# A change to a kernel

A Trainium2 kernel in Tile. Each change is traced through the code before it is run; then its result is given, and at the end why.

## The inputs

From the reference program:

~~~python
D_MODEL = 1024
BATCH = 1
SEQ = 1024
DEPTH = 2
CHUNK = 64
N_EVEN = (DEPTH + 1) // 2
N_ODD = DEPTH // 2
MIX_W = D_MODEL
A_HEADS = 8
A_HD = 64
A_W = A_HEADS * A_HD
A_DECAY_R = 32
A_AAA_R = 32
A_MV_R = 32
A_GATE_R = 96
A_COLS = 3 * A_W + A_DECAY_R + A_AAA_R + A_GATE_R
A_SPLITS = (A_W, 2 * A_W, 3 * A_W, 3 * A_W + A_DECAY_R, 3 * A_W + A_DECAY_R + A_AAA_R)
RWKV_LN_EPS = 64e-5
B_W = MIX_W - A_W
B_GROUPS = 8
B_GD = B_W // B_GROUPS
SGU_BLOCK = 128
SGU_LN_EPS = 1e-5
EVEN_COLS = A_COLS + 2 * B_W
C_HEADS = 8
C_HD = 64
C_W = C_HEADS * C_HD
D_HEADS = 4
D_HD = 128
D_W = D_HEADS * D_HD
D_CONV = 4
ODD_COLS = 4 * C_W + 4 * D_W + 2 * D_HEADS
D_FF = 2816
FFN_CONV = 3
NORM_EPS = 1e-6
kernel_name = 'hybrid_rwkv7_gmlp_hgrn2_gdn_trunk'
_first_inputs = setup_inputs
_narrow_inputs = setup_inputs
~~~

The reference program's inputs, by name, type and shape:

~~~text
x: float32 [1, 1024, 1024]
norm_mix_pre: float32 [2, 1024]
norm_mix_post: float32 [2, 1024]
norm_ffn_pre: float32 [2, 1024]
norm_ffn_post: float32 [2, 1024]
ev_w_in: float32 [1, 1024, 2720]
ev_w_out: float32 [1, 1024, 1024]
rwkv_mu: float32 [1, 1696]
rwkv_w0: float32 [1, 512]
rwkv_w_up: float32 [1, 32, 512]
rwkv_a0: float32 [1, 512]
rwkv_a_up: float32 [1, 32, 512]
rwkv_g_up: float32 [1, 96, 512]
rwkv_k_k: float32 [1, 512]
rwkv_k_a: float32 [1, 512]
rwkv_r_k: float32 [1, 8, 64]
rwkv_ln_g: float32 [1, 512]
rwkv_ln_b: float32 [1, 512]
rwkv_vres_down: float32 [0, 1024, 32]
rwkv_vres_up: float32 [0, 32, 512]
rwkv_v0: float32 [0, 512]
sgu_ln_g: float32 [1, 512]
sgu_ln_b: float32 [1, 512]
sgu_w: float32 [1, 8, 128, 128]
sgu_b: float32 [1, 8, 128]
od_w_in: float32 [1, 1024, 4104]
od_w_out: float32 [1, 1024, 1024]
hgrn_lb_logits: float32 [1, 512]
hgrn_norm_g: float32 [1, 512]
gdn_conv_w: float32 [1, 4, 1536]
gdn_a_log: float32 [1, 4]
gdn_dt_bias: float32 [1, 4]
gdn_norm_g: float32 [1, 128]
ffn_w_in: float32 [2, 1024, 5632]
ffn_conv_w: float32 [2, 3, 2816]
ffn_conv_b: float32 [2, 2816]
ffn_w_out: float32 [2, 2816, 1024]
~~~

## The kernel

This version passes the check below. Parts that the changes do not touch are left out, as marked.

~~~python
import bisect
import math
from contextlib import ExitStack
import concourse.bass as bass
import concourse.tile as tile
from concourse import bass_utils, mybir
from concourse.masks import make_identity
F32 = mybir.dt.float32
F32R = mybir.dt.float32r
AF = mybir.ActivationFunctionType
ALU = mybir.AluOpType
AX = mybir.AxisListType
PSUM = bass.MemoryType.PSUM
DRAM = bass.MemoryType.DRAM
P = 128
T = 1024
D = 1024
KT = D // P
TH = 512
NT = T // P
C = 64
NCH = TH // C
DFF = 2816
MFF = DFF // P
A_W = 512
A_COLS = 1696
KAPPA = 0.6065306597126334
I32 = mybir.dt.int32
TICK = 10.24 / 3
SAME = dict(vector=0.127, gpsimd=0.102, scalar=0.143)
EPS = 1e-6
BL = 64 * 65
TABLES = {}
# ... lines 34 to 37 left out
    def __init__(self, plan, name, eng):
        self.plan, self.name, self.eng = plan, name, eng
# ... lines 40 to 58 left out
PACE = 0.8
MARGIN = 1.0
ORDERED = ("tensor", "vector", "scalar", "gpsimd", "sync")
KEEP = ("",)
class Thread:
    def __init__(self, key, urgency, gen, kind=0):
        self.key, self.urgency, self.gen, self.kind = key, urgency, gen, kind
        self.dense = False
        self.piece, self.tiles, self.wake, self.cond, self.child, self.after = 0, 0, 0.0, None, None, ()
def family(key):
    return key[1] if key[0] == "base" else key
def fit_in(iv, t, c):
    i = len(iv)
    while i > 0 and iv[i - 1][1] > t:
        i -= 1
    while i < len(iv) and iv[i][0] < t + c:
        t = max(t, iv[i][1])
        i += 1
    iv.insert(i, (t, t + c))
    if len(iv) > 200:
        del iv[:100]
    return t
class Plan:
# ... lines 82 to 111 left out
    def touch(self, ap, n):
        for _ in range(n):
            self.access(ap, 0.0)
# ... lines 115 to 129 left out
        self.need, self.net, self.more, self.users = {}, {}, {}, {}
# ... lines 131 to 174 left out
                if out.shape[-1] <= 8 and ins[1].tensor.name.startswith("mhalf"):
# ... lines 176 to 192 left out
        def after(last):
            if last is None:
                return alone
            if last[:1] != tile[:1]:
                return alone + 0.094
            if tile:
                if last[1] != tile[1]:
                    return max(m, n) / 1200 + 0.006
                if last[2] != tile[2]:
                    return (m + n) / 1200
            return alone
        return tile, after
    def lag(self, a, b):
        if a == b:
            return 0.0
        if a == "dma":
            return 0.95
        return 0.25 if b == "tensor" else 0.2 if a == "tensor" else 0.165 if b == "gpsimd" else 0.13
    def place(self, eng, method, outs, ins, scaled=False, func=None):
        c = self.cost(eng, method, outs[0], ins, scaled)
        t = 0.0
# ... lines 214 to 229 left out
        def fit(t, c):
            i = len(iv) - 1
            while i > 0 and iv[i][0] >= t + c:
                i -= 1
            while i + 1 < len(iv) and iv[i + 1][0] < max(t, iv[i][1]) + c:
                i += 1
            return i, max(t, iv[i][1])
# ... lines 237 to 242 left out
        i, at = fit(t, c)
# ... lines 244 to 307 left out
    def safe(self, x, threads):
# ... lines 309 to 316 left out
        while wait:
            for k, (ms, y) in wait.items():
                if all(m[0] <= n for m, n in zip(ms, left)) and not any(a in wait for a in y.after) and not (
                        y.child and y.child.key in wait):
                    break
            else:
# ... lines 323 to 331 left out
    def spawn(self, key, gen):
        x = self.cur
        x.child = Thread((key, x.key), 0, gen, 1)
        self.seq += 1
        self.spawned[x.child.key] = x.key, self.seq, x.piece
        self.live.insert(self.live.index(x), x.child)
# ... lines 338 to 364 left out
class Trunk:
    kp, kahead, over, smooth = 4, 2, 1, 1
    def __init__(self, ctx, tc, a, out, past=True):
        if past is True:
            past = forecast(a)
        self.h, self.l = ([[None] * 2 for _ in range(KT)] for _ in range(2))
        self.tc, self.nc, self.a, self.out = tc, Plan(tc.nc, past, tc), a, out
        self.ctx = ctx
    def pool(self, name, bufs=1, space=None, ctx=None):
        kw = {} if space is None else {"space": space}
        return (ctx or self.ctx).enter_context(self.tc.tile_pool(name=name, bufs=bufs, **kw))
    def t(self, name, shape=(P, TH), dt=F32, tag=None):
        n = 1
        for x in shape[1:]:
            n *= x
        if tag is None:
            tag = next((g for g, size in (("S", 129), ("C", 260), ("B", 520)) if n <= size)) if n >= 100 else name
        n = self.nb.get(tag, 4)
        return self.nc.tile(self.tp.tile(list(shape), dt, tag=tag, name=name, bufs=n), tag, n)
    def bank(self, tag):
        n = self.nb[tag]
        return self.nc.tile(self.ps.tile([P, TH], F32, tag=tag, name=tag, bufs=n), tag, n)
    def pst(self):
        return self.bank("m")
    def setup(self):
# ... lines 390 to 394 left out
        self.ps = self.pool("ps", 1, PSUM)
        self.yd = [self.dp.tile([D, TH], F32, name=f"yd{i}") for i in range(2)]
        self.xd = [[self.dp.tile([D, TH], F32, name=f"xd{i}{f}") for f in range(2)] for i in range(3)]
        self.xrows = self.dp.tile([TH, D], F32, name="xrows")
        self.ident = cst.tile([P, P], F32, name="ident")
        make_identity(self.tc.nc, self.ident)
        self.mhalf = cst.tile([P, 8], F32, name="mhalf")
        nc.vector.memset(self.mhalf, -0.5)
        self.blk = cst.tile([P, P], F32, name="blk")
# ... lines 404 to 406 left out
        self.blkm = cst.tile([P, P], F32, name="blkm")
        nc.vector.tensor_scalar(out=self.blkm, in0=self.blk, scalar1=1.0 / 64, scalar2=None, op0=ALU.mult)
        self.ones = cst.tile([P, P], F32, name="ones")
        nc.vector.memset(self.ones, 1.0)
        self.sel = {1: self.ones[:, 0:1], 2: self.blk[:, 63:65]}
        self.cen = cst.tile([P, P], F32, name="cen")
        nc.vector.tensor_tensor(out=self.cen, in0=self.ident, in1=self.blkm, op=ALU.subtract)
        self.m128 = cst.tile([P, P], F32, name="m128")
# ... lines 415 to 420 left out
        self.mpair = cst.tile([P, P], F32, name="mpair")
# ... lines 422 to 424 left out
        self.eye2 = cst.tile([P, 64], F32, name="eye2")
        for b in (0, 64):
            nc.vector.tensor_copy(self.eye2[b:b + 64, :], self.ident[0:64, 0:64])
        self.lm = [cst.tile([P, 64], F32, name=f"lm{j}") for j in range(2)]
        self.ibufs, self.icount = {}, {}
        self.rst = cst.tile([P, NCH, C], F32, name="rst")
        nc.vector.memset(self.rst, 1.0)
        nc.vector.memset(self.rst[:, :, 0:1], 0.0)
        self.col = {}
        self.GT = cst.tile([P, NT, 4, 4], F32, name="GT")
        self.GE = cst.tile([P, 2, NT, 4], F32, name="GE")
        self.zl = cst.tile([P, 16], F32, name="zl")
        self.halo = cst.tile([P, 12, 3], F32, name="halo")
        self.fhalo = cst.tile([P, MFF, 2], F32, name="fhalo")
# ... lines 439 to 441 left out
        def square(name):
            return self.t(name, (64, 128))[:, 0:64]
# ... lines 444 to 463 left out
    def columns(self, part):
        nc, a, cst = self.nc, self.a, self.cst
        rows = []
        def add(names, ap):
            n = 1
            for x in ap.shape:
                n *= x
            rows.append((names, ap.rearrange("r d -> (r d)") if len(ap.shape) > 1 else ap, n // P))
# ... lines 472 to 495 left out
        for gi, g in enumerate(groups):
# ... lines 497 to 502 left out
            ct = cst.tile([P, P], F32, name=f"col{part}{gi}")
# ... lines 504 to 510 left out
        for n, c in (("hng", 0.5), ("gng", 0.5), ("w0", 0.5), ("a0", 0.5)):
            h = cst.tile([P, 8], F32, name="h" + n)
# ... lines 513 to 515 left out
        self.c1mu = cst.tile([P, 12], F32, name="c1mu")
# ... lines 517 to 519 left out
        for nb in (2, 4):
            self.ibufs[nb] = [self.dp.tile([2, 2 * nb, BL], F32, name=f"ir{nb}{i}") for i in range(4)]
# ... lines 522 to 524 left out
    def split(self, hi, lo, src):
        nc = self.nc
        nc.scalar.copy(hi, src)
        nc.vector.tensor_tensor(out=lo, in0=src, in1=hi.bitcast(F32), op=ALU.subtract)
    def wtile(self, tag, dt=F32R, nk=KT, cw=P):
        n = self.nb[tag]
        return self.nc.tile(self.wp.tile([P, nk, cw], dt, tag=tag, name=tag, bufs=n), tag, n)
# ... lines 532 to 536 left out
        def fetch():
            ks = parts[len(raws)]
            raw = self.wtile("wr", F32, len(ks), cw)
            r = r0 + ks[0] * P
            if load:
                load(raw, r, len(ks))
            else:
                nc.sync.dma_start(raw, w[r:r + len(ks) * P, c0:c0 + cw].rearrange("(k p) c -> p k c", p=P))
            raws.append(raw)
# ... lines 546 to 568 left out
    def hx(self, hf):
        return [(self.h[k][hf], self.l[k][hf]) for k in range(KT)]
    def hsplit(self, k, f, src):
        self.h[k][f], self.l[k][f] = self.t("h", dt=F32R), self.t("l", dt=F32R)
        if src is not None:
            self.split(self.h[k][f], self.l[k][f], src)
    def first_loads(self, hf):
        xss = [[self.t("xt") for q in range(2)] for i in range(4)]
        for i in range(4):
            t = hf * 4 + i
            for q in range(2):
                self.nc.sync.dma_start(xss[i][q], self.a["x"][0, t * P:(t + 1) * P, q * TH:(q + 1) * TH])
        return xss
# ... lines 582 to 608 left out
    def first_rows(self, hf, xss):
        nc = self.nc
        for k in range(KT):
            yield [xs[k // 4] for xs in xss]
            ps = self.pst()
            for i in range(4):
                nc.tensor.transpose(ps[:, i * P:(i + 1) * P], xss[i][k // 4][:, (k % 4) * P:(k % 4 + 1) * P], self.ident)
            o = self.t("xo")
            nc.scalar.copy(o, ps)
            nc.sync.dma_start(self.xd[2][hf][k * P:(k + 1) * P], o)
    def square_sum(self, s, x):
        sq = self.t("sq")
        self.nc.scalar.activation(sq, x, AF.Square)
        if s is None:
            return sq
        self.nc.vector.tensor_tensor(out=s, in0=s, in1=sq, op=ALU.add)
        return s
    def inv_rms(self, s):
        ps = yield from self.rsqrt(s, 1, 1.0 / D, EPS)
        rs = self.t("rs")
        self.nc.scalar.copy(rs, ps)
        return rs
    def turned(self, r, c):
        ps = self.pst()
        for i in range(4):
            self.nc.tensor.transpose(ps[:, i * P:(i + 1) * P], r[:, i * P:(i + 1) * P], self.ident)
        o = self.t("xo")
        self.nc.scalar.copy(o, ps)
        self.nc.sync.dma_start(self.xrows[:, c * P:(c + 1) * P].rearrange("(i p) c -> p i c", p=P),
                               o.rearrange("p (i c) -> p i c", i=4))
# ... lines 639 to 642 left out
        def load():
            c = len(xs)
            if c < KT:
                xs.append(self.t("xt"))
                nc.sync.dma_start(xs[c], xin[c * P:(c + 1) * P])
# ... lines 648 to 650 left out
        rs = yield from self.inv_rms(s)
# ... lines 652 to 666 left out
        rs = yield from self.inv_rms(s)
# ... lines 668 to 682 left out
        def load():
            c = len(xs)
            if c < KT:
                xs.append(self.t("xt"))
                nc.sync.dma_start(xs[c], self.xd[0][hf][c * P:(c + 1) * P])
# ... lines 688 to 691 left out
        rs = yield from self.inv_rms(s)
# ... lines 693 to 707 left out
    def last_rows(self, acc):
# ... lines 709 to 711 left out
        def turn(n):
            nonlocal first, banks
            if n % 4 == 0:
                banks = [self.pst() for i in range(4)]
            for i in range(4):
                nc.tensor.transpose(banks[i][:, n % 4 * P:(n % 4 + 1) * P], ya[n][:, i * P:(i + 1) * P], self.ident)
            if n == 3:
                first = [self.t("yq") for i in range(4)]
                for i in range(4):
                    nc.scalar.copy(first[i], banks[i])
# ... lines 722 to 739 left out
        yield xs, s, sq, ya[KT - 1], turn, lambda: (first, banks)
    def last_sum(self, xs, s, sq, ya, turn, parts):
        nc = self.nc
        self.nc.cur.urgency = 0
        yield [s]
        ps = self.pst()
# ... lines 746 to 756 left out
        for q, part in enumerate(parts()):
# ... lines 758 to 813 left out
        at = 0
# ... lines 815 to 845 left out
    def gelu2(self, x, tmp):
        nc = self.nc
        nc.scalar.activation(tmp, x, AF.Square)
        nc.vector.scalar_tensor_tensor(out=tmp, in0=tmp, scalar=1.0 / 0.044715, in1=x, op0=ALU.add, op1=ALU.mult)
        nc.scalar.activation(tmp, tmp, AF.Tanh, scale=0.044715 * (2.0 / math.pi) ** 0.5)
        nc.vector.scalar_tensor_tensor(out=x, in0=tmp, scalar=1.0, in1=x, op0=ALU.add, op1=ALU.mult)
    def inverse_base(self, Ap, nb, res):
        nc = self.nc
        n = 8 * nb
        PT = self.t("iPT", (P, 2, 16, 16))
        Q = PT[0:n, 0]
        nc.gpsimd.memset(Q, 0.0)
        nc.gpsimd.memset(Q.rearrange("p r c -> p (r c)")[:, 0:256:17], 1.0)
        B = self.dp.tile([2, nb, BL], F32, name=f"ib{nb}", bufs=8)
# ... lines 860 to 862 left out
        def blocks(v):
            return v.rearrange("b (k q) -> (b k) q", k=4)[:, 0:1024].rearrange("n (r c) -> n r c", c=64)[:, :, 0:16]
        yield [B]
        N = self.t("iN", (P, 16, 16))
# ... lines 867 to 878 left out
        R = self.ibufs[nb][self.icount[nb] % len(self.ibufs[nb])]
# ... lines 880 to 889 left out
    def inverse(self, Ap, R, nb):
        nc = self.nc
        W = nb * 64
        def each(fn):
            for b in range(nb):
                for r in (0, 64):
                    fn(slice(r, r + 64), b)
        def wide(t):
            return t[:, 0:W].rearrange("p (b c) -> p b c", c=64)
        Pm, Tm = R[:, 0], R[:, 1]
        for j in range(2):
            yield [Ap, Tm]
            ps = self.pst()
            pv = wide(ps)
            T0, P0 = Tm, Pm
            each(lambda s, b: nc.tensor.matmul(pv[s, b], Ap[s, b], T0[s, b], start=True, stop=True))
            U = self.t("iU", (P, nb, 64))
            nc.vector.tensor_tensor(out=U, in0=pv, in1=self.lm[j].unsqueeze(1).to_broadcast([P, nb, 64]), op=ALU.mult)
            yield [U]
            ps = self.pst()
            pp = ps[:, 0:2 * W].rearrange("p (g b c) -> p g b c", g=2, c=64)
            if j == 0:
                each(lambda s, b: nc.tensor.matmul(pp[s, 1, b], P0[s, b], U[s, b], start=True, stop=True))
            each(lambda s, b: nc.tensor.matmul(pp[s, 0, b], U[s, b], P0[s, b], start=True, stop=True))
            if j == 0:
                PT = self.t("iQ", (P, 2, nb, 64))
# ... lines 916 to 920 left out
        return Pm
    def rsqrt(self, x, heads, scale, eps):
        nc = self.nc
        n = x.shape[1] // P
        ps = self.pst()
        for i in range(n):
            nc.tensor.matmul(ps[:, i * heads:(i + 1) * heads], x[:, i * P:(i + 1) * P], self.sel[heads],
                             start=True, stop=True)
        r = self.t("rt", (P, 4))[:, 0:n * heads]
        nc.vector.tensor_scalar(out=r, in0=ps[:, 0:n * heads], scalar1=scale, scalar2=eps, op0=ALU.mult, op1=ALU.add)
        nc.gpsimd.tensor_tensor(out=r, in0=r, in1=self.mhalf[:, 0:n * heads], op=ALU.pow)
        if heads == 1:
            wide = [r[:, i:i + 1].to_broadcast([P, P]) for i in range(n)]
        else:
            rw = self.t("rw", (P, n, P))
            nc.scalar.copy(rw.rearrange("p n (h c) -> p (n h) c", h=heads),
                           r.unsqueeze(2).to_broadcast([P, n * heads, P // heads]))
            wide = [rw[:, i] for i in range(n)]
        yield wide
        ps = self.pst()
        for i in range(n):
            nc.tensor.transpose(ps[:, i * P:(i + 1) * P], wide[i], self.ident)
        return ps[:, 0:n * P]
    def sigmoid(self, out, x, bias=0.0):
        nc = self.nc
        nc.scalar.activation(out, x, AF.Tanh, scale=0.5, bias=bias)
        nc.vector.tensor_scalar(out=out, in0=out, scalar1=0.5, scalar2=0.5, op0=ALU.mult, op1=ALU.add)
    def silu2(self, out, x):
        nc = self.nc
        nc.scalar.activation(out, x, AF.Tanh, scale=0.5)
        nc.vector.scalar_tensor_tensor(out=out, in0=out, scalar=1.0, in1=x, op0=ALU.add, op1=ALU.mult)
    def shifted(self, c0, hf, mu, c1mu, rows, name, i):
        nc = self.nc
        ps = yield from self.dense(self.a["ev_w_in"][0], 0, c0, lambda: (0, hf) in self.ready and self.hx(hf), rows if rows > 64 else P)
        z = self.t(name)
        nc.scalar.activation(z[0:rows], ps[0:rows], AF.Copy, scale=c1mu)
        nc.vector.scalar_tensor_tensor(out=z[0:rows, 1:TH], in0=ps[0:rows, 0:TH - 1], scalar=mu,
                                       in1=z[0:rows, 1:TH], op0=ALU.mult, op1=ALU.add)
        last = self.zl[0:rows, i:i + 1]
# ... lines 960 to 965 left out
    def rwkv_lora(self):
        nc, a = self.nc, self.a
        self.mu2 = mu2 = self.cst.tile([P, 4], F32, name="mu2")
        nc.sync.dma_start(mu2[0:64, 0:1], a["rwkv_mu"][0, 1536:1600].unsqueeze(1))
        nc.sync.dma_start(mu2[0:96, 1:2], a["rwkv_mu"][0, 1600:1696].unsqueeze(1))
        for n, i in ((64, 0), (96, 1)):
            nc.vector.tensor_scalar(out=mu2[0:n, 2 + i:3 + i], in0=mu2[0:n, i:i + 1], scalar1=-1.0, scalar2=1.0,
                                    op0=ALU.mult, op1=ALU.add)
    def rwkv_dense(self, hf):
# ... lines 975 to 985 left out
        for j in range(4):
            yield lambda: not (j > self.started[(0, hf)] + self.ahead)
            zs = []
            for q in range(3):
                m = q * 4 + j
                z = yield from self.shifted(m * P, hf, self.col["mu"][:, m:m + 1], self.c1mu[:, m:m + 1], P, f"z{q}", m)
                zs.append(z)
            self.z[("r", hf, j)] = (zs, L1, L2, wup, gup)
    def rwkv_unit(self, j, u, NC):
        nc = self.nc
        hf, at = divmod(u * NC * C, TH)
        self.started[(0, hf)] = max(self.started[(0, hf)], j)
        zs, L1, L2, wup, gup = self.z[("r", hf, j)]
        I = NC // 2
        W = NC * C
        col = {n: self.col[n][:, j:j + 1] for n in ("k_k", "k_a", "r_k", "ln_g", "ln_b", "hw0", "ha0")}
# ... lines 1002 to 1006 left out
        ps = m()
# ... lines 1008 to 1010 left out
        ps = m()
# ... lines 1012 to 1025 left out
        nc.scalar.activation(dg, dg, AF.Exp, scale=-KAPPA)
# ... lines 1027 to 1030 left out
        nc.scalar.activation(dd, dd, AF.Exp, scale=-KAPPA)
        ep = dd
        kk = t("kk", (P, W))
        nc.scalar.activation(kk, k, AF.Square, scale=col["k_k"])
# ... lines 1035 to 1044 left out
        ps = m()
        nc.tensor.matmul(ps[:, 0:W], self.blk, rn, start=True, stop=True)
        bon = t("bon", (P, W))
        nc.vector.tensor_tensor(out=bon, in0=v, in1=ps[:, 0:W], op=ALU.mult)
        PR = t("PR", (P, I, 2, 2, C))
        QM = t("QM", (P, I, 2, 2, C))
        ep4 = ep.rearrange("p (i e) c -> p i e c", e=2)
        en4 = en.rearrange("p (i e) c -> p i e c", e=2)
        def q4(x):
            return x.rearrange("p (i e c) -> p i e c", e=2, c=C)
# ... lines 1055 to 1061 left out
        SC = [t(f"SC{h}", (P, I, 2, P)) for h in range(2)]
# ... lines 1063 to 1082 left out
        QT = t("QT", (P, I, 2, P))
# ... lines 1084 to 1089 left out
        PT = t("PT", (P, I, P))
        ps = m()
# ... lines 1092 to 1096 left out
        ST = t("ST", (P, I, 2, 2, C))
        pv = ps[:, W:2 * W].rearrange("p (i h c) -> p i h c", i=I, h=2)
# ... lines 1099 to 1102 left out
        ps = m()
# ... lines 1104 to 1109 left out
        X = t("X", (P, 2, I, C))
# ... lines 1111 to 1115 left out
        ps = m()
# ... lines 1117 to 1123 left out
        WT = t("WT", (P, I, 2, C))
        for e in range(2):
            s = slice(64 - 64 * e, 128 - 64 * e)
            ps = m()
            for i in range(I):
                for h in range(2):
                    nc.tensor.matmul(ps[64 * h:64 * h + 64, i * C:(i + 1) * C], PT[s, i, 64 * h:64 * h + 64], Pm[s, h, i],
                                     start=True, stop=True)
            nc.scalar.copy(WT[:, :, 1 - e], ps[:, 0:I * C].rearrange("p (i c) -> p i c", i=I))
        yield lambda: not (("r", j, u) not in self.st)
        state = self.st.pop(("r", j, u))
        Z = [t(f"Z{n}", (P, P)) for n in range(NC)]
# ... lines 1136 to 1138 left out
        if state is not None:
            for h in range(2):
                s = slice(64 * h, 64 * h + 64)
                nc.vector.tensor_scalar(out=Z[0][s, s], in0=state[s], scalar1=e0[s], scalar2=None, op0=ALU.mult)
        for n in range(NC):
            i, e = n // 2, n % 2
            qs = slice(64 - 64 * e, 128 - 64 * e)
            first = state is None and n == 0
            if first:
                nc.vector.tensor_copy(ST[qs, i, e], U0[qs, i])
            else:
                yield [Z[n], WT]
                pw = self.bank("m")
                nc.tensor.matmul(pw[:, 0:P], WT[:, i].rearrange("p e c -> p (e c)"), Z[n], start=True, stop=True)
                nc.vector.tensor_tensor(out=ST[qs, i, e], in0=U0[qs, i],
                                        in1=pw[qs, 0:P].rearrange("p (h c) -> p h c", h=2), op=ALU.subtract)
                Zd = t("Zd", (P, P))
                nc.scalar.activation(Zd, Z[n], AF.Copy, scale=dg[:, n])
            yield [ST]
            pz = self.bank("m")
            nc.tensor.matmul(pz[:, 0:P], QT[:, i, e], ST[:, i, e].rearrange("p h c -> p (h c)"), start=True, stop=True)
            for h in range(2):
                s = slice(64 * h, 64 * h + 64)
                zn = Z[n + 1][s, s] if n + 1 < NC else fin[s]
                if first:
                    nc.vector.tensor_scalar(out=zn, in0=pz[s, s], scalar1=dg[s, n], scalar2=None, op0=ALU.mult)
                else:
                    nc.vector.scalar_tensor_tensor(out=zn, in0=pz[s, s], scalar=dg[s, n], in1=Zd[s, s],
                                                   op0=ALU.mult, op1=ALU.add)
        self.st[("r", j, u + 1)] = fin
        py = m()
        for n in range(NC):
            for h in range(2):
                s = slice(64 * h, 64 * h + 64)
                nc.tensor.matmul(py[s, n * C:(n + 1) * C], Z[n][s, s], PR[s, n // 2, 1, 1 - n % 2], start=n == 0, stop=False)
        for n in range(NC):
            i, e = n // 2, n % 2
            for h in range(2):
                s = slice(64 * h, 64 * h + 64)
                nc.tensor.matmul(py[s, n * C:(n + 1) * C], ST[:, i, e, h], SC[h][:, i, e, C:P], start=False, stop=n == NC - 1)
        sq = t("sq", (P, W))
        nc.scalar.activation(sq, py[:, 0:W], AF.Square)
        yy = t("yc", (P, W))
        nc.vector.tensor_copy(yy, py[:, 0:W])
        yield [sq]
        rs = yield from self.rsqrt(sq, 2, 1.0 / 64, 64e-5)
        nc.vector.scalar_tensor_tensor(out=yy, in0=yy, scalar=col["ln_g"], in1=rs, op0=ALU.mult, op1=ALU.mult)
        nc.vector.scalar_tensor_tensor(out=yy, in0=yy, scalar=col["ln_b"], in1=bon, op0=ALU.add, op1=ALU.add)
        yield [yy]
        pg = m()
        nc.tensor.matmul(pg[:, 0:W], gup[0:96, cs], L2[0:96, half], start=True, stop=True)
        nc.vector.tensor_tensor(out=yy, in0=yy, in1=pg[:, 0:W], op=ALU.mult)
        nc.sync.dma_start(self.yd[hf][cs, at:at + W], yy)
        self.done[(0, hf)] += 1
    def sgu(self, hf):
        nc, a, t = self.nc, self.a, self.t
        win = a["ev_w_in"][0]
        gv = []
        for j in range(4):
            ps = yield from self.dense(win, 0, A_COLS + A_W + j * P, self.hx(hf))
            gv.append(t("gv"))
            nc.scalar.activation(gv[j], ps, AF.Gelu)
        raw = [t("wraw", (P, 4, P)) for g in range(2)]
        wT = []
        for g0 in range(2):
            nc.sync.dma_start(raw[g0], a["sgu_w"][0, 4 * g0:4 * g0 + 4].rearrange("g i j -> i g j"))
            nc.vector.memset(raw[g0][0:64, :, 64:128], 0.0)
            yield [raw[g0]]
            ps = self.pst()
            for x in range(4):
                nc.tensor.transpose(ps[:, x * P:(x + 1) * P], raw[g0][:, x, :], self.ident)
            w = t("wT", (P, 4, P))
            nc.vector.tensor_copy(w, ps.rearrange("p (g i) -> p g i", g=4))
            wT.append(w)
        bs = t("bs", (P, 4, P))
        for par in range(2):
            nc.sync.dma_start(bs[64 * par:64 * par + 64],
                              a["sgu_b"][0, par::2, :].unsqueeze(0).partition_broadcast(64))
        gb = [t("sgb") for _ in range(2)]
        nc.sync.dma_start(gb[0], a["sgu_ln_g"][0:1].partition_broadcast(P))
        nc.sync.dma_start(gb[1], a["sgu_ln_b"][0:1].partition_broadcast(P))
        for b in range(4):
            o = b * P
            yield gv
            ps = self.pst()
            for j in range(4):
                nc.tensor.transpose(ps[:, j * P:(j + 1) * P], gv[j][:, o:o + P], self.ident)
            pg = ps.rearrange("p (g c) -> p g c", c=64)
            mean = t("mean", (P, 8))
            nc.vector.tensor_reduce(out=mean, in_=pg, axis=AX.X, op=ALU.add)
            nc.vector.tensor_scalar(out=mean, in0=mean, scalar1=1.0 / 64, scalar2=None, op0=ALU.mult)
            xc = t("xc", (P, 8, 64))
            nc.vector.tensor_tensor(out=xc, in0=pg, in1=mean.unsqueeze(2).to_broadcast([P, 8, 64]), op=ALU.subtract)
            sq = t("sq", (P, 8, 64))
            nc.scalar.activation(sq, xc, AF.Square)
            var = t("var", (P, 8))
# ... lines 1235 to 1256 left out
    def hgrn_bounds(self):
        nc = self.nc
        lg = self.col["lb"]
        lb = self.cst.tile([P, 4, 4], F32, name="lbt")
# ... lines 1261 to 1289 left out
    def hgrn_unit(self, j, u, NC):
        nc, t, m = self.nc, self.t, self.pst
        I, W = NC // 2, NC * C
        hf, at = divmod(u * W, TH)
        self.started[(1, hf)] = max(self.started[(1, hf)], 2 * j + 1)
        q, f, v, gate, lf = (z[:, at:at + W] for z in self.z[("h", hf, j)])
# ... lines 1296 to 1309 left out
        nc.scalar.activation(en, dd, AF.Exp, scale=-1.0)
        nc.scalar.activation(dd, dd, AF.Exp)
        def n3(x):
            return x.rearrange("p (n c) -> p n c", c=C)
        nc.vector.tensor_tensor(out=n3(q), in0=n3(q), in1=dd, op=ALU.mult)
        K = t("K", (P, NC, C))
        nc.vector.scalar_tensor_tensor(out=K, in0=n3(f), scalar=1.0, in1=en, op0=ALU.subtract, op1=ALU.mult, reverse0=True)
        Q = n3(q)
        yield [K, q]
        ps = m()
        for i in range(I):
            nc.tensor.transpose(ps[:, i * P:(i + 1) * P], K[:, 2 * i:2 * i + 2].rearrange("p n c -> p (n c)"), self.ident)
        for i in range(I):
            nc.tensor.transpose(ps[:, W + i * P:W + (i + 1) * P], v[:, i * P:(i + 1) * P], self.ident)
        KV = t("KV", (P, 2, I, 2, C))
        nc.scalar.copy(KV, ps[:, 0:2 * W].rearrange("p (g i h c) -> p g i h c", g=2, i=I, h=2))
        KT_, VT = KV[:, 0], KV[:, 1]
        SC, pss = [], [m(), m()]
        for i in range(I):
            pr = slice(2 * i, 2 * i + 2)
            for h in range(2):
                s = slice(64 * h, 64 * h + 64)
                nc.tensor.matmul(pss[h][:, i * P:(i + 1) * P], K[s, pr].rearrange("p n c -> p (n c)"), Q[s, pr], start=True, stop=True)
        for h in range(2):
            sc = t(f"SC{h}", (P, I, P))
            nc.vector.tensor_tensor(out=sc, in0=pss[h][:, 0:W].rearrange("p (i c) -> p i c", i=I),
                                    in1=self.mpair.unsqueeze(1).to_broadcast([P, I, P]), op=ALU.mult)
            SC.append(sc)
        yield [KV]
        add = t("add", (P, C, NC))
        for e in range(2):
            s = slice(64 * e, 64 * e + 64)
            ps = m()
            for i in range(I):
                for h in range(2):
                    nc.tensor.matmul(ps[64 * h:64 * h + 64, i * C:(i + 1) * C], KT_[s, i, h], VT[s, i, h], start=True, stop=True)
            nc.vector.tensor_tensor(out=add.rearrange("p c (i e) -> p c i e", e=2)[:, :, :, e],
                                    in0=ps[:, 0:I * C].rearrange("p (i c) -> p c i", i=I),
                                    in1=dg[:, e::2, 0].unsqueeze(1).to_broadcast([P, C, I]), op=ALU.mult)
        d0 = t("d0", (P, C, NC))
        nc.gpsimd.tensor_copy(d0, dg[:, :, 0].unsqueeze(1).to_broadcast([P, C, NC]))
        nc.gpsimd.memset(d0[:, :, 0:1], 0.0)
        yield lambda: not (("h", j, u) not in self.st)
        state = self.st.pop(("h", j, u))
        S0 = None
        if state is not None:
            S0 = t("S0", (P, C))
            nc.vector.tensor_scalar(out=S0, in0=state, scalar1=e0, scalar2=None, op0=ALU.mult)
            nc.vector.scalar_tensor_tensor(out=add[:, :, 0], in0=S0, scalar=dg[:, 0], in1=add[:, :, 0],
                                           op0=ALU.mult, op1=ALU.add)
        R = t("R", (P, C, NC))
        nc.vector.tensor_tensor_scan(out=R.rearrange("p c n -> p (c n)"), data0=d0.rearrange("p c n -> p (c n)"),
                                     data1=add.rearrange("p c n -> p (c n)"), initial=0.0, op0=ALU.mult, op1=ALU.add)
        fin = t("hfin", (P, C))
        nc.gpsimd.tensor_copy(fin, R[:, :, NC - 1])
        self.st[("h", j, u + 1)] = fin
        yield [R, SC[1]]
        py = m()
        for i in range(I):
            for h in range(2):
                nc.tensor.matmul(py[64 * h:64 * h + 64, i * P:(i + 1) * P], VT[:, i, h], SC[h][:, i], start=i == 0, stop=False)
        for n in range(0 if S0 is not None else 1, NC):
            for h in range(2):
                s = slice(64 * h, 64 * h + 64)
                nc.tensor.matmul(py[s, n * C:(n + 1) * C], R[s, :, n - 1] if n else S0[s], Q[s, n], start=False, stop=n == NC - 1)
        yy = t("yy", (P, W))
        nc.vector.tensor_copy(yy, py[:, 0:W])
        sq = t("sq", (P, W))
        nc.scalar.activation(sq, py[:, 0:W], AF.Square)
        yield [sq]
        rs = yield from self.rsqrt(sq, 2, 1.0 / 64, 4 * EPS)
        nc.vector.scalar_tensor_tensor(out=yy, in0=yy, scalar=self.col["hhng"][:, j:j + 1], in1=rs, op0=ALU.mult, op1=ALU.mult)
        nc.vector.tensor_tensor(out=yy, in0=yy, in1=gate, op=ALU.mult)
        nc.sync.dma_start(self.yd[hf][j * P:(j + 1) * P, at:at + W], yy)
        self.done[(1, hf)] += 1
    def gdn_gates(self, hf):
        nc, a, GT = self.nc, self.a, self.GT
        win = a["od_w_in"][0]
        if hf == 0:
            self.rows = self.dp.tile([8, T], F32, name="rows")
            self.par = par = self.cst.tile([P, 3], F32, name="gpar")
            nc.sync.dma_start(par[32:36, 0:1], a["gdn_a_log"][0].unsqueeze(1))
            nc.sync.dma_start(par[32:36, 1:2], a["gdn_dt_bias"][0].unsqueeze(1))
            nc.scalar.activation(par[32:36, 2:3], par[32:36, 0:1], AF.Exp)
            nc.vector.tensor_scalar(out=par[32:36, 2:3], in0=par[32:36, 2:3], scalar1=-1.0, scalar2=None, op0=ALU.mult)
        rows, par = self.rows, self.par
        def load(raw, r, nk):
            nc.gpsimd.memset(raw, 0.0)
            for o, c0 in ((0, 8 * A_W), (32, 8 * A_W + 4)):
                nc.sync.dma_start(raw[:, :, o:o + 4], win[r:r + nk * P, c0:c0 + 4].rearrange("(k p) c -> p k c", p=P))
        RB, xa, tm = (self.t(n) for n in ("RB", "xa", "tm"))
        nc.gpsimd.memset(RB, 0.0)
        A = slice(32, 36)
        ps = yield from self.dense(win, 0, 0, self.hx(hf), load=load)
        self.sigmoid(RB[0:4], ps[0:4])
        nc.scalar.activation(xa[A], ps[A], AF.Identity, bias=par[A, 1:2])
        nc.vector.scalar_tensor_tensor(out=tm[A], in0=xa[A], scalar=-1.0, in1=xa[A], op0=ALU.mult, op1=ALU.min)
        nc.scalar.activation(tm[A], tm[A], AF.Exp)
        nc.scalar.activation(tm[A], tm[A], AF.Ln, bias=1.0)
        nc.vector.scalar_tensor_tensor(out=tm[A], in0=xa[A], scalar=0.0, in1=tm[A], op0=ALU.max, op1=ALU.add)
        nc.vector.tensor_scalar(out=tm[A], in0=tm[A], scalar1=par[A, 2:3], scalar2=None, op0=ALU.mult)
        rst = self.rst.rearrange("p n c -> p (n c)")
        nc.vector.tensor_tensor_scan(out=RB[A], data0=rst[A], data1=tm[A], initial=0.0, op0=ALU.mult, op1=ALU.add)
        s = slice(hf * TH, (hf + 1) * TH)
        nc.sync.dma_start(rows[0:4, s], RB[0:4])
        nc.sync.dma_start(rows[4:8, s], RB[A])
        nc.scalar.activation(tm[0:4], RB[A], AF.Exp)
        nc.vector.tensor_tensor(out=RB[64:68], in0=tm[0:4], in1=RB[0:4], op=ALU.mult)
        g3 = RB[A].rearrange("p (n c) -> p n c", c=C)
        nc.vector.tensor_tensor(out=xa[A].rearrange("p (n c) -> p n c", c=C),
                                in0=g3[:, :, C - 1:C].to_broadcast([4, NCH, C]), in1=g3, op=ALU.subtract)
        nc.scalar.activation(RB[96:100], xa[A], AF.Exp)
        yield [RB]
        ps = self.pst()
        for x in range(4):
            nc.tensor.transpose(ps[:, x * P:(x + 1) * P], RB[:, x * P:(x + 1) * P], self.ident)
        nc.vector.tensor_copy(GT[:, hf * 4:hf * 4 + 4], ps.rearrange("p (x g r) -> p x g r", x=4, g=4)[:, :, :, 0:4])
        for e in range(2):
            nc.vector.tensor_scalar(out=self.GE[:, e, hf * 4:hf * 4 + 4], in0=GT[:, hf * 4:hf * 4 + 4, 3],
                                    scalar1=self.blk[:, 64 * e:64 * e + 1], scalar2=None, op0=ALU.mult)
        nc.vector.tensor_scalar(out=GT[:, hf * 4:hf * 4 + 4, 0], in0=GT[:, hf * 4:hf * 4 + 4, 0], scalar1=0.5, scalar2=None,
                                op0=ALU.mult)
# ... lines 1432 to 1450 left out
    def gdn_conv(self, m, hf, ps):
# ... lines 1452 to 1466 left out
        return s
    def gdn_unit_norm(self, z, scale):
        nc = self.nc
        sq = self.t("sq")
        nc.scalar.activation(sq, z, AF.Square)
        yield [sq]
        rs = yield from self.rsqrt(sq, 1, 1.0, 4 * EPS)
        nc.vector.scalar_tensor_tensor(out=z, in0=z, scalar=scale, in1=rs, op0=ALU.mult, op1=ALU.mult)
    def gdn_unit(self, h, u, NC):
        nc, t, m = self.nc, self.t, self.pst
        I, W = NC // 2, NC * C
        hf, at = divmod(u * W, TH)
        self.started[(1, hf)] = max(self.started[(1, hf)], 2 * h)
        q, k, v, zz, bb, gc = (z[:, at:at + W] for z in self.z[("g", hf, h)])
        GT = self.GT
        tt = slice(I * u, I * u + I)
        def n3(x):
            return x.rearrange("p (n c) -> p n c", c=C)
        gc4 = gc.rearrange("p (i e c) -> p i e c", e=2, c=C)
        E = t("E", (P, I, C))
# ... lines 1487 to 1500 left out
        KQ = t("KQ", (P, NC, 2, C))
        nc.vector.tensor_tensor(out=KQ[:, :, 0], in0=n3(k), in1=n3(bb), op=ALU.mult)
        nc.gpsimd.tensor_copy(KQ[:, :, 1], n3(q))
        qe = eg
        nc.vector.tensor_tensor(out=qe, in0=q, in1=eg, op=ALU.mult)
        yield [KQ]
        ps = m()
# ... lines 1508 to 1514 left out
        SC = t("SC", (P, I, P))
# ... lines 1516 to 1523 left out
        def sc(g):
            return (GT[:, tt, g, h] if g < 4 else self.GE[:, g - 4, tt, h]).unsqueeze(2).to_broadcast([P, I, P])
        ps = m()
# ... lines 1527 to 1538 left out
        ps = m()
        for i in range(I):
            for s in (slice(0, 64), slice(64, 128)):
                nc.tensor.matmul(ps[s, i * P:(i + 1) * P], Pm[s, i], Vb[s, i], start=True, stop=True)
        U0 = t("U0", (P, I, P))
        nc.scalar.copy(U0, ps[:, 0:W].rearrange("p (i c) -> p i c", i=I))
        WT = t("WT", (P, I, 2, C))
        pss = [m(), m()]
        for i in range(I):
            for e in range(2):
                s = slice(64 * e, 64 * e + 64)
                nc.tensor.matmul(pss[e][:, i * C:(i + 1) * C], Kb[s, i], Pm[s, i], start=True, stop=True)
        for e in range(2):
            nc.scalar.copy(WT[:, :, e], pss[e][:, 0:I * C].rearrange("p (i c) -> p i c", i=I))
# ... lines 1553 to 1557 left out
        S = [state]
        Vn = t("Vn", (P, I, P))
        nc.gpsimd.memset(Vn, 0.0)
        for n in range(NC):
            i, e = n // 2, n % 2
            s = slice(64 * e, 64 * e + 64)
            yield [S[n], WT]
            pw = self.bank("m")
            nc.tensor.matmul(pw[:, 0:P], WT[:, i].rearrange("p e c -> p (e c)"), S[n], start=True, stop=True)
            nc.vector.tensor_tensor(out=Vn[s, i], in0=U0[s, i], in1=pw[s, 0:P], op=ALU.subtract)
            yield [Vn]
            pz = self.bank("m")
            nc.tensor.matmul(pz[:, 0:P], Kd[e][:, i], Vn[:, i], start=True, stop=True)
            sn = t("Sn", (P, P)) if n + 1 < NC else self.t("gst", (P, P), tag="gst")
            nc.vector.scalar_tensor_tensor(out=sn, in0=S[n], scalar=egl[:, n:n + 1], in1=pz[:, 0:P],
                                           op0=ALU.mult, op1=ALU.add)
            S.append(sn)
        self.st[("g", h, u + 1)] = S[NC]
        py = m()
        for i in range(I):
            nc.tensor.matmul(py[:, i * P:(i + 1) * P], Vn[:, i], SC[:, i], start=True, stop=False)
            for n in (2 * i, 2 * i + 1):
                nc.tensor.matmul(py[:, n * C:(n + 1) * C], S[n], n3(qe)[:, n], start=False, stop=n % 2 == 1)
        yy = t("yy", (P, W))
        nc.vector.tensor_copy(yy, py[:, 0:W])
        sq = t("sq", (P, W))
        nc.scalar.activation(sq, py[:, 0:W], AF.Square)
        yield [sq]
        rs = yield from self.rsqrt(sq, 1, 1.0 / P, EPS)
        nc.vector.scalar_tensor_tensor(out=yy, in0=yy, scalar=self.col["hgng"], in1=rs, op0=ALU.mult, op1=ALU.mult)
        nc.vector.tensor_tensor(out=yy, in0=yy, in1=zz, op=ALU.mult)
        nc.sync.dma_start(self.yd[hf][A_W + h * P:A_W + (h + 1) * P, at:at + W], yy)
        self.done[(1, hf)] += 1
    def mixers(self):
        for l in range(2):
            for hf in range(2):
                if l:
                    yield lambda: (l, hf) in self.ready
                else:
                    yield lambda: hasattr(self, "mu2")
                if l == 0:
                    self.units += [self.unit("r", hf, j, hf * 2 + u) for j in range(4) for u in range(2)]
                    yield from self.rwkv_dense(hf)
                    self.ready.add(f"d0{hf}")
                else:
                    if hf == 0:
                        self.hgrn_bounds()
                    yield from self.gdn_gates(hf)
                    for j in range(4):
                        self.units += [self.unit(n, hf, j, hf * 2 + u) for n in "gh" for u in range(2)]
                    for j in range(4):
                        for i, f in enumerate((self.gdn_dense, self.hgrn_dense)):
                            yield lambda: 2 * j + i <= self.started[(1, hf)] + self.ahead
                            yield from f(hf, j)
    def unit(self, kind, hf, j, u):
        f = dict(r=self.rwkv_unit, g=self.gdn_unit, h=self.hgrn_unit)[kind]
        x = Thread((kind, j, u), self.urg["unit"], f(j, u, 4))
        x.cond = lambda: (kind, hf, j) in self.z
        x.after = [(kind, j, u - 1)]
        return x
    def start(self, hf):
        if hf == 0:
            self.columns(0)
        self.xss[hf] = xs = self.first_loads(hf)
        if hf == 0:
            self.rwkv_lora()
        yield from self.first_norm(hf, xs)
        self.ready.add((0, hf))
        if hf == 0:
            self.masks()
            self.columns(1)
    def rows(self, hf):
        yield from self.first_rows(hf, self.xss[hf])
        self.ready.add(("x", hf))
    def run(self):
# ... lines 1633 to 1642 left out
        def add(kind, l, hf, gen, cond):
            x = Thread((kind, l, hf), self.urg[kind], gen, 2 if kind == "mixers" else 1)
            x.cond = cond
            threads.append(x)
# ... lines 1647 to 1660 left out
        for c in self.nc.order.values():
            c.sort(key=lambda k: k[:2])
            for (_, _, a, _), (_, _, b, name) in zip(c, c[1:]):
                if name.startswith(KEEP):
                    self.tc.add_manual_dep(b, a.name, mybir.DependencyInfo(mybir.DependencyClass.NoSync,
# ... lines 1666 to 1668 left out
def forecast(a):
    import concourse.bacc as bacc
    nc = bacc.Bacc("TRN2", target_bir_lowering=False, num_devices=1)
    b = {n: nc.dram_tensor(n, a[n].shape, F32, kind="ExternalInput").ap() for n in _INS}
    out = nc.dram_tensor("out", (1, T, D), F32, kind="ExternalOutput").ap()
    try:
        with tile.TileContext(nc) as tc, ExitStack() as ctx:
            trunk = Trunk(ctx, tc, b, out[0], past=None)
            trunk.run()
            raise Traced
    except Traced:
        return trunk.nc.digest()
_INS = ["x", "norm_mix_pre", "norm_mix_post", "norm_ffn_pre", "norm_ffn_post", "ev_w_in", "ev_w_out", "rwkv_mu",
# ... lines 1682 to 1685 left out
def kernel(**inputs):
# ... lines 1687 to 1691 left out
    for name in _INS:
        x = np.ascontiguousarray(inputs[name])
        arrays[f"in_{name}"] = x
        aps[name] = nc.dram_tensor(f"in_{name}", x.shape, mybir.dt.from_np(x.dtype), kind="ExternalInput").ap()
    out = nc.dram_tensor("out_0_dram", (1, T, D), F32, kind="ExternalOutput").ap()
# ... lines 1697 to 1701 left out
~~~

## The check

Each version is built for the chip and then run in the instruction-level simulator with its race detector on. The run must end, and the outputs must be finite and agree with the reference within bounds. A version can fail by a data race, a semaphore race, a deadlock, NaN or inf, wrong values, a read of memory that it has not written, or a refusal by the build. The simulator fills memory that was never written with NaN and refuses most reads of bytes that still belong to an earlier tile. Tile gives a tile its slot at its first write; tiles of one tag take their slots in the order in which the code first writes them, while other ready work may be reordered; a deadlock over slots is found when the kernel is built. The race detector takes semaphore waits and drains, with what follows from them, as order. Queue order serves between TensorE's matmuls and transposes, except in the row-tile case below; on another engine it does not order a compute instruction's write after an earlier compute instruction's read, whatever the distance. It also counts as data races, when nothing orders them, two engines on one PSUM bank and 32-partition quadrant, reads included; two matmuls from different row tiles of one tiling mode into one bank and quadrant; and two Pool instructions in which different Q7 cores both read or both write the same 16 partitions, the cores being counted from each operand's start partition. A wait on an engine's compute instruction covers its earlier compute instructions. Most reads of SBUF or PSUM bytes last written under another tensor's name are refused, padding included.

## Change 1, to the kernel above

~~~diff
--- before.py
+++ after.py
@@ -941,6 +941,28 @@
         for i in range(n):
             nc.tensor.transpose(ps[:, i * P:(i + 1) * P], wide[i], self.ident)
         return ps[:, 0:n * P]
+    def normed_rows(self, pys, n, scale, eps):
+        nc, heads = self.nc, len(pys)
+        W = heads * pys[0].shape[1] * pys[0].shape[2]
+        def part(x, h):
+            return x.rearrange("p (i h c) -> p i h c", h=heads, c=pys[0].shape[2])[:, :, h]
+        sq = self.t("sq", (P, W))
+        for h, py in enumerate(pys):
+            nc.scalar.activation(part(sq, h), py, AF.Square)
+        r = self.t("rt", (P, 4))[:, 0:n]
+        nc.vector.tensor_reduce(out=r, in_=sq.rearrange("p (n c) -> p n c", n=n), op=ALU.add, axis=AX.X)
+        nc.vector.tensor_scalar(out=r, in0=r, scalar1=scale, scalar2=eps, op0=ALU.mult, op1=ALU.add)
+        nc.gpsimd.tensor_tensor(out=r, in0=r, in1=self.mhalf[:, 0:n], op=ALU.pow)
+        yt = self.t("yt", (P, W))
+        for h, py in enumerate(pys):
+            k, c = py.shape[1:]
+            rh = r[:, h::heads] if heads > 1 else r
+            nc.vector.tensor_tensor(out=part(yt, h), in0=py, in1=rh.unsqueeze(2).to_broadcast([P, k, c]), op=ALU.mult)
+        yield [yt]
+        ps = self.pst()
+        for i in range(W // P):
+            nc.tensor.transpose(ps[:, i * P:(i + 1) * P], yt[:, i * P:(i + 1) * P], self.ident)
+        return ps[:, 0:W]
     def sigmoid(self, out, x, bias=0.0):
         nc = self.nc
         nc.scalar.activation(out, x, AF.Tanh, scale=0.5, bias=bias)
@@ -1167,23 +1189,19 @@
                                                    op0=ALU.mult, op1=ALU.add)
         self.st[("r", j, u + 1)] = fin
         py = m()
+        pv = py[:, 0:W].rearrange("p (i h c) -> p i h c", i=I, h=2)
         for n in range(NC):
-            for h in range(2):
-                s = slice(64 * h, 64 * h + 64)
-                nc.tensor.matmul(py[s, n * C:(n + 1) * C], Z[n][s, s], PR[s, n // 2, 1, 1 - n % 2], start=n == 0, stop=False)
+            ts = slice(64 * (n % 2), 64 * (n % 2) + 64)
+            nc.tensor.matmul(py[ts, n // 2 * P:n // 2 * P + P], PR[:, n // 2, 1, 1 - n % 2], Z[n], start=n < 2, stop=False)
         for n in range(NC):
             i, e = n // 2, n % 2
+            ts = slice(64 * e, 64 * e + 64)
             for h in range(2):
-                s = slice(64 * h, 64 * h + 64)
-                nc.tensor.matmul(py[s, n * C:(n + 1) * C], ST[:, i, e, h], SC[h][:, i, e, C:P], start=False, stop=n == NC - 1)
-        sq = t("sq", (P, W))
-        nc.scalar.activation(sq, py[:, 0:W], AF.Square)
-        yy = t("yc", (P, W))
-        nc.vector.tensor_copy(yy, py[:, 0:W])
-        yield [sq]
-        rs = yield from self.rsqrt(sq, 2, 1.0 / 64, 64e-5)
-        nc.vector.scalar_tensor_tensor(out=yy, in0=yy, scalar=col["ln_g"], in1=rs, op0=ALU.mult, op1=ALU.mult)
-        nc.vector.scalar_tensor_tensor(out=yy, in0=yy, scalar=col["ln_b"], in1=bon, op0=ALU.add, op1=ALU.add)
+                nc.tensor.matmul(pv[ts, i, h], SC[h][:, i, e, C:P], ST[:, i, e, h], start=False, stop=n >= NC - 2 and h == 1)
+        ps = yield from self.normed_rows([py[:, 0:W].rearrange("p (n c) -> p n c", c=C)], 2 * I, 1.0 / 64, 64e-5)
+        yy = t("yy", (P, W))
+        nc.scalar.activation(yy, ps, AF.Identity, scale=col["ln_g"], bias=col["ln_b"])
+        nc.vector.tensor_tensor(out=yy, in0=yy, in1=bon, op=ALU.add)
         yield [yy]
         pg = m()
         nc.tensor.matmul(pg[:, 0:W], gup[0:96, cs], L2[0:96, half], start=True, stop=True)
@@ -1364,22 +1382,18 @@
         nc.gpsimd.tensor_copy(fin, R[:, :, NC - 1])
         self.st[("h", j, u + 1)] = fin
         yield [R, SC[1]]
-        py = m()
+        pys = [x[:, 0:I * C].rearrange("p (i c) -> p i c", i=I) for x in (m(), m())]
         for i in range(I):
             for h in range(2):
-                nc.tensor.matmul(py[64 * h:64 * h + 64, i * P:(i + 1) * P], VT[:, i, h], SC[h][:, i], start=i == 0, stop=False)
+                nc.tensor.matmul(pys[h][:, i], SC[h][:, i], VT[:, i, h], start=i == 0, stop=False)
         for n in range(0 if S0 is not None else 1, NC):
+            ts = slice(64 * (n % 2), 64 * (n % 2) + 64)
             for h in range(2):
                 s = slice(64 * h, 64 * h + 64)
-                nc.tensor.matmul(py[s, n * C:(n + 1) * C], R[s, :, n - 1] if n else S0[s], Q[s, n], start=False, stop=n == NC - 1)
+                nc.tensor.matmul(pys[h][ts, n // 2], Q[s, n], R[s, :, n - 1] if n else S0[s], start=False, stop=n >= NC - 2)
+        ps = yield from self.normed_rows(pys, 2 * I, 1.0 / 64, 4 * EPS)
         yy = t("yy", (P, W))
-        nc.vector.tensor_copy(yy, py[:, 0:W])
-        sq = t("sq", (P, W))
-        nc.scalar.activation(sq, py[:, 0:W], AF.Square)
-        yield [sq]
-        rs = yield from self.rsqrt(sq, 2, 1.0 / 64, 4 * EPS)
-        nc.vector.scalar_tensor_tensor(out=yy, in0=yy, scalar=self.col["hhng"][:, j:j + 1], in1=rs, op0=ALU.mult, op1=ALU.mult)
-        nc.vector.tensor_tensor(out=yy, in0=yy, in1=gate, op=ALU.mult)
+        nc.vector.scalar_tensor_tensor(out=yy, in0=ps, scalar=self.col["hhng"][:, j:j + 1], in1=gate, op0=ALU.mult, op1=ALU.mult)
         nc.sync.dma_start(self.yd[hf][j * P:(j + 1) * P, at:at + W], yy)
         self.done[(1, hf)] += 1
     def gdn_gates(self, hf):
@@ -1575,17 +1589,13 @@
         self.st[("g", h, u + 1)] = S[NC]
         py = m()
         for i in range(I):
-            nc.tensor.matmul(py[:, i * P:(i + 1) * P], Vn[:, i], SC[:, i], start=True, stop=False)
-            for n in (2 * i, 2 * i + 1):
-                nc.tensor.matmul(py[:, n * C:(n + 1) * C], S[n], n3(qe)[:, n], start=False, stop=n % 2 == 1)
+            nc.tensor.matmul(py[:, i * P:(i + 1) * P], SC[:, i], Vn[:, i], start=i == 0, stop=False)
+        for n in range(NC):
+            i, ts = n // 2, slice(64 * (n % 2), 64 * (n % 2) + 64)
+            nc.tensor.matmul(py[ts, i * P:(i + 1) * P], n3(qe)[:, n], S[n], start=False, stop=n >= NC - 2)
+        ps = yield from self.normed_rows([py[:, 0:W].rearrange("p (n c) -> p n c", c=P)], I, 1.0 / P, EPS)
         yy = t("yy", (P, W))
-        nc.vector.tensor_copy(yy, py[:, 0:W])
-        sq = t("sq", (P, W))
-        nc.scalar.activation(sq, py[:, 0:W], AF.Square)
-        yield [sq]
-        rs = yield from self.rsqrt(sq, 1, 1.0 / P, EPS)
-        nc.vector.scalar_tensor_tensor(out=yy, in0=yy, scalar=self.col["hgng"], in1=rs, op0=ALU.mult, op1=ALU.mult)
-        nc.vector.tensor_tensor(out=yy, in0=yy, in1=zz, op=ALU.mult)
+        nc.vector.scalar_tensor_tensor(out=yy, in0=ps, scalar=self.col["hgng"], in1=zz, op0=ALU.mult, op1=ALU.mult)
         nc.sync.dma_start(self.yd[hf][A_W + h * P:A_W + (h + 1) * P, at:at + W], yy)
         self.done[(1, hf)] += 1
     def mixers(self):
~~~

### Trace

1. Hunks.
- Hunk 1 adds `normed_rows`: tiles "sq", "rt", "yt", `mhalf`, one PSUM bank of tag "m".
- Hunk 2, `rwkv_unit`: the output matmuls swap operands, so `py` holds tokens on partitions; `Z[n]` is read whole; `start=n < 2`; new epilogue.
- Hunk 3, `hgrn_unit`: two banks `pys`, one per head, operands swapped.
- Hunk 4, `gdn_unit`: operands swapped, `start=i == 0`.

2. Numbers. `unit` calls `f(j, u, 4)`, so NC=4, I=2, W=256, C=64.

3. `normed_rows` shapes. RWKV: one view [128,4,64], heads=1, W=1·4·64=256, n=4; the reduce sums 64-column groups into `r` [128,4]. HGRN: two views [128,2,64], W=256, n=4; `part` lays `sq` out as (i h c), so group index is 2i+h and `r[:, h::2]` gives indices h and 2+h, matching. GDN: one view [128,2,128], n=2, groups of 128. `mhalf` has 8 columns and "rt" 4; both suffice. Every column of `sq` and `yt` is written before the reduce or the transpose reads it.

4. Operand legality. The GpSimd `pow` touches `r` and `mhalf`, both SBUF. The VectorE multiply has one PSUM input (`py`) and one SBUF input. The HGRN and GDN epilogues have `ps` in PSUM, with a scalar and `gate`/`zz` in SBUF. The new ScalarE Identity uses pointer scale and bias from `col`, SBUF columns. ScalarE `Square` on `py` and the VectorE multiply on `py` share a bank: the multiply needs `r`, which depends through reduce, tensor_scalar and pow on all Squares (`for h` finishes before the reduce), so the waits chain them. The reduce then `tensor_scalar` on `r` is a same-engine read-after-write on a tracked tile, for which Tile generates the semaphore.

5. RWKV accumulation flags. The Trainium skill, "PSUM — Partial Sum Buffer", states that a starting matmul clears written-bits over the whole bank on the quadrants it writes, and later ones overwrite where the bit is clear.
- n=0: partitions 0:64, columns 0:128, start; clears quadrants 0,1.
- n=1: partitions 64:128, columns 0:128, start; clears quadrants 2,3.
- n=2: 0:64, columns 128:256, bits clear, overwrites. n=3: the same on 64:128.
- Second loop: `pv[ts, i, h]` is columns i·128+h·64, bits set, adds.
No start follows an open partial sum in the quadrants it clears.

6. RWKV values. `PR[:, i, 1, 1-e]` is [128 channels, 64 tokens] as lhsT, and `Z[n]` [128,128] as rhs. out[t, v] sums over all 128 channels, which equals the old per-head product only if `Z[n]` is block diagonal with zero off-diagonals. The printed code writes only `Z[..][s, s]`. The existing `matmul(pw, WT, Z[n])` reads the whole tile and uses `pw[qs, 0:P]` for both heads, which already requires zero off-diagonal blocks for every n except the `first` case.

7. Is `Z[0]` fully written when `state is None`? That trip skips `pw`, and the printed code writes nothing to `Z[0]`; yet the old loop read `Z[0][s, s]` at n=0 unconditionally. So lines 1136 to 1138, left out, write `Z[0]` in this case. The same three lines must supply the off-diagonal zeros of `Z[1..3]` (step 6) and also define `fin`. Whether they cover `Z[0]` whole is not printed. With a state present, `Z[0]` is read whole by `pw` and only its diagonal is written afterwards, so those lines already write its off-diagonals ahead of `if state is not None`. Both printed constraints on `Z[0]` point to a whole-tile write; no printed line gives an unwritten read.

8. RWKV row tiles. All new matmuls take K=128 (`PR[:, ...]`, `SC[h][:, ...]`, `ST[:, ...]`), starting at partition 0, with M=64 on column tile 0 or 64. One row tile only, so queue order serves. The second loop reads the same slices as before with roles exchanged: out is [64 tokens, 64 values], added at head h's columns.

9. RWKV return layout. `yt` block i has partition e·64+t, column h·64+c. The transpose gives partition h·64+c, column i·128+e·64+t = n·64+t with n=2i+e: the old layout of `yy`, `bon` and `pg`. Old result: y·g·rs + b + bon. New: (y·rs)·g + b, then + bon. Equal. "yy" with 256 elements takes tag "C", as "yc" did.

10. HGRN flags and tiles. First loop: `SC[h][:, i]` [128,128] lhsT, `VT[:, i, h]` [128,64] rhs, out [128 tokens, 64]. i=0 starts in each bank across four quadrants; i=1 overwrites columns 64:128. Second loop, n=0 (with `S0`): partitions 0:64, block 0; n=1: 64:128, block 0; n=2: 0:64, block 1; n=3: 64:128, block 1; all add. With `S0` None, n=0 is skipped and the first loop's value stands. `Q[s, n]` is [64 channels, 64 tokens], `R[s, :, n-1]` [64 channels, 64 values], both starting at 64h.

11. Do row tiles collide? Head 0 uses row tile 0, head 1 row tile 64, in 64×64 mode. The same skill page forbids different row tiles writing one bank together; `pys[h]` gives each head its own `m()` bank, which removes it. Within bank 1, the full-array matmuls of the first loop precede row-tile-64 matmuls; these are different tiling modes, and the race rule covers row tiles of one mode. The strided `R` slice now is the moving operand, with step 4 within a partition row, a legal pattern.

12. GDN. `SC[:, i]` lhsT, `Vn[:, i]` rhs: out [128 tokens, 128 values], K=128. i=0 starts, i=1 overwrites columns 128:256. `n3(qe)[:, n]` [128,64] against `S[n]` [128,128] adds on partitions 64e, block i, for n=0..3. `S[0]` was read whole before. The transpose gives values on partitions, tokens i·128+e·64+t, and `hgng` stays a per-partition scalar. Scale 1/128 and EPS unchanged.

13. Slots. HGRN holds two "m" banks, as `pss = [m(), m()]` already does. Both are last read by the `yt` multiplies before `yield [yt]`, and the transpose bank is taken after it, so no unit holds a bank across that yield. Tag "C" load: `sq` and `yt` live together, against `sq`, `yy` and `rw` before; `yy` comes later. `self.nb`, `Plan.safe`, `cost` and `tile` are left out; the test `out.shape[-1] <= 8` on "mhalf" fits `r`.

14. Removed blocks. The `rsqrt` calls, the early `py` copy and `yield [sq]` go; each remaining read depends on its producer tile, and the DMA still waits on the last `yy` write.

15. Forecast. No printed line yields a race, a bad flag or a wrong layout. The riskiest new access is the whole read of `Z[0]` at n=0; `matmul(pw[:, 0:P], ..., Z[n], ...)` with only diagonal writes under `if state is not None` shows the zeroing precedes both cases. The HGRN row-tile hazard is closed by the two banks in `pys`. A slot deadlock through the left-out planner remains possible but unsupported. The version should pass.

Verdict before the run: it passes the check (chance of passing: 77 in 100).

### Result

The version passed the check.

## Why change 1 passed

A near version failed with a data race:

~~~text
PsumBankConflict: PSUM bank conflict (core 0): PE WRITE(m_2184) and the earlier PE WRITE(m_2184) both use PSUM bank 2, partitions 0-31, and nothing orders them: the earlier instruction is PE instruction #854 and engine PE is only synchronized with PE instructions through #836. PSUM collision: two Tensor Engine matmuls from different row tiles (stationary operands at SBUF partitions 0 and 64, tiling mode 64x64) write the same PSUM bank quadrant (partitions 0-63 and 0-63) without ordering. The PE array runs different row tiles of one tiling mode concurrently; on trn2 this is NRT error 1004 (PSUM_COLLISION) at 4 or more fp32 columns per matmul and silently wrong sums at 1-2 columns.
[cut]
~~~

From that version to this one (the hunks that bear on the fault; 4 others are left out):

~~~diff
--- before.py
+++ after.py
@@ -1187,7 +1193,5 @@
         for n in range(NC):
             ts = slice(64 * (n % 2), 64 * (n % 2) + 64)
-            for h in range(2):
-                s = slice(64 * h, 64 * h + 64)
-                nc.tensor.matmul(pv[ts, n // 2, h], PR[s, n // 2, 1, 1 - n % 2], Z[n][s, s], start=n < 2 and h == 0, stop=False)
+            nc.tensor.matmul(py[ts, n // 2 * P:n // 2 * P + P], PR[:, n // 2, 1, 1 - n % 2], Z[n], start=n < 2, stop=False)
         for n in range(NC):
             i, e = n // 2, n % 2
@@ -1379,16 +1383,14 @@
         self.st[("h", j, u + 1)] = fin
         yield [R, SC[1]]
-        py = m()
-        pv = py[:, 0:W].rearrange("p (i h c) -> p i h c", i=I, h=2)
+        pys = [x[:, 0:I * C].rearrange("p (i c) -> p i c", i=I) for x in (m(), m())]
         for i in range(I):
             for h in range(2):
-                nc.tensor.matmul(pv[:, i, h], SC[h][:, i], VT[:, i, h], start=i == 0 and h == 0, stop=False)
+                nc.tensor.matmul(pys[h][:, i], SC[h][:, i], VT[:, i, h], start=i == 0, stop=False)
         for n in range(0 if S0 is not None else 1, NC):
             ts = slice(64 * (n % 2), 64 * (n % 2) + 64)
             for h in range(2):
                 s = slice(64 * h, 64 * h + 64)
-                nc.tensor.matmul(pv[ts, n // 2, h], Q[s, n], R[s, :, n - 1] if n else S0[s], start=False,
-                                 stop=n >= NC - 2 and h == 1)
-        ps = yield from self.normed_rows(py, W, 2 * I, 1.0 / 64, 4 * EPS)
+                nc.tensor.matmul(pys[h][ts, n // 2], Q[s, n], R[s, :, n - 1] if n else S0[s], start=False, stop=n >= NC - 2)
+        ps = yield from self.normed_rows(pys, 2 * I, 1.0 / 64, 4 * EPS)
         yy = t("yy", (P, W))
         nc.vector.scalar_tensor_tensor(out=yy, in0=ps, scalar=self.col["hhng"][:, j:j + 1], in1=gate, op0=ALU.mult, op1=ALU.mult)
~~~

Swapping operands moves the output partitions from the head slice `s` to the token slice `ts`, so per-head matmuls no longer land in separate quadrants. The rule comes from the check and from the Trainium skill, "PSUM — Partial Sum Buffer": TensorE writes from different row tiles of one tiling mode into one bank and quadrant collide, and queue order does not separate them. The message agrees with that measurement. The vendor wording the skill quotes is wider and covers the whole bank.

The near version ran `matmul(pv[ts, n // 2, h], PR[s, ...], Z[n][s, s])` in `rwkv_unit` and `matmul(pv[ts, n // 2, h], Q[s, n], ...)` in `hgrn_unit`. For even n, heads 0 and 1 have stationary operands at partitions 0 and 64, 64x64, and both write partitions 0-63 of one bank, as the message describes. The pair in `m_2184` is likely RWKV's, since that layer comes first. The HGRN pair has the same form; its failure alone is not run. The kernel before the change wrote `py[s, ...]`, one partition half per head.

Two edits close the hazard. RWKV issues one 128-row matmul, `PR[:, n // 2, 1, 1 - n % 2]` against the whole `Z[n]`, which needs zero off-diagonal blocks. HGRN writes `pys[h][ts, n // 2]`, one bank per head from `(m(), m())`.

On a chip. No chip run of this version is shown, and a pass in the simulator leaves that open.

The trace in hindsight. Steps 8 and 11 decided it: one row tile in RWKV, one bank per head in HGRN. Step 15 ranked the `Z[0]` read above this hazard.

Step 13 is false in "`sq` and `yt` live together". The reduce is the last read of `sq`, and the first write of `yt` needs `r`, which follows that reduce. Its "`rw` before" holds for RWKV and HGRN only, since GDN called `rsqrt` with one head. Even there `rw` was not live with `sq`: its first write follows the matmuls that read `sq` last.

Step 7 inferred the zeroing of `Z` from left-out lines, and step 15's "shows" overstates this, since with `state` None the printed lines force only the diagonal of `Z[0]`. Step 13 rested on a planner printed only in part; it calls `Plan.safe` left out, though part of its loop is printed. The pass settles both: `Z[0]` is written whole with agreeing values, and no slot deadlock arises. Step 11's mixed tiling modes in one bank are cleared for the simulator only.

To carry over. When a change swaps matmul operands so that output partitions follow tokens rather than heads, list each matmul's stationary start partition, bank and output quadrants. Two row tiles of one tiling mode that meet in a bank and quadrant need a remedy, such as separate banks or quadrants, a wait or an explicit drain between them, or one full-row matmul whose extra blocks are known to be zero.
